# A change to a kernel

A Trainium2 kernel in raw Bass for eight cores. Each change is traced through the code before it is run; then its result is given, and at the end why.

## The inputs

From the reference program:

~~~python
D_MODEL = 2048
BATCH = 4
SEQ = 2048
DEPTH = 1
PLE_DIM = 256
EPS = 1e-6
NEG = -1e30
POOL_WIDTH = D_MODEL // 2
POOL_WINDOWS = (2, 4, 8, 16)
POOL_GROUPS = len(POOL_WINDOWS)
POOL_GROUP_DIM = POOL_WIDTH // POOL_GROUPS
HEAD_DIM = 128
N_HEADS = (D_MODEL // 2) // HEAD_DIM
N_KV_GROUPS = 2
HEADS_PER_GROUP = N_HEADS // N_KV_GROUPS
NSA_WIDTH = N_HEADS * HEAD_DIM
KV_WIDTH = N_KV_GROUPS * HEAD_DIM
N_BRANCH = 3
IN_WIDTH = POOL_WIDTH + NSA_WIDTH + 6 * KV_WIDTH + N_HEADS * N_BRANCH
ATTN_SCALE = HEAD_DIM ** -0.5
CMP_BLOCK = 32
CMP_STRIDE = 16
CMP_HIDDEN = 128
SEL_BLOCK = 64
N_SELECT = 16
SEL_QCHUNK = 32
WINDOW = 512
WIN_QBLOCK = 128
ROPE_THETA = 500000.0
ROPE_DIM = HEAD_DIM // 4
D_FF = -(-8 * D_MODEL // (3 * 256)) * 256
kernel_name = "hymba_pool_nsa_swiglu_ple"
def setup_inputs(seed: int = 0) -> dict:
    key = jax.random.key(seed)
    ks = jax.random.split(key, 24)
    f32 = jnp.float32
    L = DEPTH
    def nrm(k, shape, scale):
        return jax.random.normal(k, shape, f32) * scale
    def gain(k, shape):
        return 1.0 + 0.02 * jax.random.normal(k, shape, f32)
    return {
        'x': jax.random.normal(ks[0], (BATCH, SEQ, D_MODEL), f32),
        'p': jax.random.normal(ks[1], (DEPTH, BATCH, SEQ, PLE_DIM), f32),
        'in_norm_g': gain(ks[2], (L, D_MODEL)),
        'w_in': nrm(ks[3], (L, D_MODEL, IN_WIDTH), D_MODEL ** -0.5),
        'pool_w': nrm(ks[4], (L, POOL_GROUPS, POOL_GROUP_DIM, POOL_GROUP_DIM), POOL_GROUP_DIM ** -0.5),
        'pool_scale': gain(ks[5], (L, POOL_WIDTH)),
        'cmp_k_pe': nrm(ks[6], (L, CMP_BLOCK, HEAD_DIM), 0.02),
        'cmp_k_w1': nrm(ks[7], (L, CMP_BLOCK * HEAD_DIM, CMP_HIDDEN), (CMP_BLOCK * HEAD_DIM) ** -0.5),
        'cmp_k_w2': nrm(ks[8], (L, CMP_HIDDEN, HEAD_DIM), CMP_HIDDEN ** -0.5),
        'cmp_v_pe': nrm(ks[9], (L, CMP_BLOCK, HEAD_DIM), 0.02),
        'cmp_v_w1': nrm(ks[10], (L, CMP_BLOCK * HEAD_DIM, CMP_HIDDEN), (CMP_BLOCK * HEAD_DIM) ** -0.5),
        'cmp_v_w2': nrm(ks[11], (L, CMP_HIDDEN, HEAD_DIM), CMP_HIDDEN ** -0.5),
        'w_out': nrm(ks[12], (L, D_MODEL, D_MODEL), D_MODEL ** -0.5),
        'ffn_norm_g': gain(ks[13], (L, D_MODEL)),
        'w_gate': nrm(ks[14], (L, D_MODEL, D_FF), D_MODEL ** -0.5),
        'w_up': nrm(ks[15], (L, D_MODEL, D_FF), D_MODEL ** -0.5),
        'w_down': nrm(ks[16], (L, D_FF, D_MODEL), D_FF ** -0.5),
        'ple_norm_g': gain(ks[17], (L, D_MODEL)),
        'w_ple_gate': nrm(ks[18], (L, D_MODEL, D_MODEL), D_MODEL ** -0.5),
        'w_ple_proj': nrm(ks[19], (L, PLE_DIM, D_MODEL), PLE_DIM ** -0.5),
        'final_norm_g': gain(ks[20], (D_MODEL,)),
    }
~~~

## The kernel

This version passes the check below. Parts that the changes do not touch are left out, as marked.

~~~python
import numpy as np
from contextlib import ExitStack
import concourse.bass as bass
import concourse.mybir as mybir
from concourse.bass_utils import run_bass_kernel_spmd
F32 = mybir.dt.float32
BF16 = mybir.dt.bfloat16
AF = mybir.ActivationFunctionType
ALU = mybir.AluOpType
BIG = 1.0e30
SCALE = 128.0 ** -0.5
ARENA_BYTES = 212000
X_ORDER = [0, 1, 4, 6, 12, 2, 3, 5, 7, 13, 14, 15, 8, 9, 10, 11]
NQ_FF = [(0, 12), (12, 22), (22, 34), (34, 44)]
class Signal:
# ... lines 16 to 20 left out
    def up(self, point):
        self.n += 1
        self.counts[point] = self.n
        return self.sem, 1
    def landed(self, point):
        self.n += 16
        self.counts[point] = self.n
        return self.sem, 16
    def at(self, point):
        return self.sem, self.counts[point] if self.counted else 1
class Arena:
# ... lines 32 to 34 left out
    def view(self, off, shape, dtype=F32, parts=128):
        shape = list(shape)
        n = int(np.prod(shape))
        nb = n * (2 if dtype == BF16 else 4)
        assert off % 4 == 0 and nb % 4 == 0, (off, nb)
        assert off + nb <= self.nbytes, ("arena overflow", off, nb)
        ap = self.t[0:parts, off // 4:(off + nb) // 4]
        if dtype == BF16:
            ap = ap.bitcast(BF16)
        if len(shape) == 2:
            ap = ap.rearrange("p (a b) -> p a b", a=shape[0])
        elif len(shape) == 3:
            ap = ap.rearrange("p (a b c) -> p a b c", a=shape[0], b=shape[1])
        elif len(shape) == 4:
            ap = ap.rearrange("p (a b c d) -> p a b c d", a=shape[0], b=shape[1], c=shape[2])
        return ap
# ... lines 51 to 63 left out
def plan_projection():
    plan = []
# ... lines 66 to 73 left out
        before = tenant.get(b)
# ... lines 75 to 88 left out
    def step(new=None):
# ... lines 90 to 99 left out
    def proj(kind, lt, extra=()):
        b, before = bank((kind, lt))
# ... lines 102 to 178 left out
        b, before = bank((5, i))
# ... lines 180 to 187 left out
        proj(4, 2 * i + 1, first.pop(0) if i in (3, 5, 6) else [])
    kept = len(plan)
    while begun or moved:
# ... lines 191 to 220 stand in the diff
        for q in range(4):
            for cc in range(2):
                n = (gi * 4 + q) * 2 + cc
# ... lines 224 to 228 left out
    plan = []
# ... lines 230 to 252 left out
    credit = 0.0
    loaded = False
    deferred = []
# ... lines 256 to 262 stand in the diff
                elif f[0] == "c3":
                    on7(f)
                else:
                    plan.append(f)
            plan.append(("A", i, nbank) + steps[i])
# ... lines 268 to 270 left out
        if credit >= 1.0 and len(fill) > 1:
            due = pour()
            credit -= 1.0
# ... lines 274 to 279 stand in the diff
            plan.append(("B", j) + steps[j])
            if si == nst - 1:
                plan.append(("ev", oi, br))
                if br == 2:
# ... lines 284 to 295 left out
    plan = []
# ... lines 297 to 423 left out
def emit(counts, counted):
# ... lines 425 to 431 left out
    wU_d = din("wU", [8, 128, 16 * 128])
# ... lines 433 to 442 left out
    wout_d = din("wout", [4, 128, 16 * 512])
# ... lines 444 to 459 left out
    A = Arena(nc, ARENA_BYTES)
    banks = st.enter_context(nc.psum_tensor("ps", [128, 4096], F32))[:].rearrange("p (b c) -> p b c", b=8)
    ps = [banks[:, i, :] for i in range(8)]
    psb = [p.bitcast(BF16) for p in ps]
    def signal(name):
        return Signal(st.enter_context(nc.semaphore(name)), counts.setdefault(name, {}), counted)
    def flat(ap):
        return ap.rearrange("p a b -> p (a b)")
    CONST_END = 26624
    CC = Carver(A, 0, CONST_END, "const")
    tri = CC.take([3, 128], BF16)
    ident = tri[:, 0, :]
    diag = tri[:, 1, :]
    upst = tri[:, 2, :]
    cvalid = CC.take([1024], BF16)
    Emat = CC.take([16, 128], BF16)
# ... lines 476 to 479 left out
    vb = CC.take([8])
# ... lines 481 to 497 left out
    PC = Carver(A, CONST_END, ARENA_BYTES, "persist")
    Q_OFF = PC.p
    qT = PC.take([2, 8, 4, 128], BF16)
    K_OFF = PC.p
    kall = PC.take([8, 2048], BF16)
    v1 = PC.take([4, 16, 132], BF16)
    YMIX_OFF = PC.p
# ... lines 505 to 509 left out
    SLOT = {"A": T0 + 65536, "B": YMIX_OFF + 16384, "C": Q_OFF}
    END0 = T0 + 65536 + 16384
# ... lines 512 to 531 left out
    kph = kall[:, 4:8].rearrange("p r (l n) -> p r l n", l=16)
    w1 = [A.view(YMIX_OFF + 8192 * i, [32, 128], BF16) for i in range(2)]
    x_, y_, z_ = (hid[:, i, 0:254] for i in range(3))
    wA, wB, wC = (A.view(SLOT[c], [16, 512], BF16) for c in "ABC")
    w_of = {0: wA, 1: wB, 2: wC, 3: wA, 4: wB}
    AC = Carver(A, K_OFF + 16384, K_OFF + 32768, "attn")
    negT = AC.take([4, 128], BF16)
    PTc = AC.take([4, 128], BF16)
    ocmp = [AC.take([4, 128]) for _ in range(2)]
    osel = AC.take([4, 128])
# ... lines 542 to 555 stand in the diff
    wo = [A.view(T0 + 16384 * (1 + q), [16, 512], BF16) for q in range(4)]
    hres = [A.view(CONST_END + m * 4096, [2, 512], F32) for m in range(16)]
    a2T = [A.view(T0 + 16384, [16, 512], BF16), A.view(T0 + 32768, [16, 512], BF16)]
    wgu = [A.view(T0, [16, 256], BF16), A.view(T0 + 8192, [16, 256], BF16),
           A.view(D_END, [16, 256], BF16), A.view(D_END + 8192, [16, 256], BF16)]
    hT = A.view(T0 + 49152, [12, 1024], BF16)
    wdn = [A.view(D_END + 16384, [12, 512], BF16), A.view(T0 + 49152 + 24576, [12, 512], BF16)]
    wdx = A.view(T0, [12, 512], BF16)
# ... lines 564 to 567 left out
    sqL = flat(diagr)
    GF = Carver(A, GF_OFF, GF_OFF + 8192, "gf")
    pT = GF.take([2, 1024], BF16)
    wpp = [GF.take([2, 512], BF16) for _ in range(2)] + [A.view(T0 + 49152 + 32768 + 2048 * i, [2, 512], BF16) for i in range(2)]
    sgt = [A.view(D_END + 28672 + 2048 * i, [512], F32) for i in range(2)]
    wpg = [A.view(D_END, [16, 512], BF16), A.view(T0, [16, 512], BF16),
           A.view(T0 + 49152, [16, 512], BF16), A.view(T0 + 49152 + 16384, [16, 512], BF16)]
    outt = [A.view(D_END + 16384 + 2048 * i, [512], F32) for i in range(6)] + [A.view(D_END + 2048 * i, [512], F32) for i in range(8)]
    og = A.view(T0, [16, 256], F32)
    bcS = A.view(T0 + 16384, [256], F32)
    bcZ = A.view(T0 + 16384 + 1024, [512], F32)
    l_gcol, l_tri, l_idf, l_cos, l_sin, l_invc, l_psc, l_vb, l_selb, l_cval, l_E = (
        signal("l_" + n) for n in "gcol tri idf cos sin invc psc vb selb cval E".split())
    l_xs = [signal(f"l_xs{i}") for i in range(4)]
    l_w = {(c, s): signal(f"l_w{c}{s}") for c in "ABC" for s in range(4)}
    l_pe = [signal(f"l_pe{i}") for i in range(2)]
    l_w1 = [signal(f"l_w1{i}") for i in range(2)]
    l_w2 = [signal(f"l_w2{i}") for i in range(2)]
# ... lines 586 to 591 stand in the diff
    l_gu = [signal(f"l_gu{i}") for i in range(4)]
    l_dn = [signal(f"l_dn{i}") for i in range(2)]
    l_dx = signal("l_dx")
    l_pg = [l_wo[q] for q in range(4)]
    l_pp = [l_wU[q] for q in range(4)]
    d_out = [l_h[k] for k in range(14)]
    d_og = [signal("d_og0"), l_h[14], signal("d_og2"), l_h[15], signal("d_og4"), l_cos]
    pe_grp, pe_tr, pe_st, pe_bc, pe_cb, pe_hid, pe_co = (signal("pe_" + n) for n in "grp tr st bc cb hid co".split())
    pe_s, pe_c1, pe_pv, pe_yt, pe_neg, pe_u, pe_yp = (signal("pe_" + n) for n in "s c1 pv yt neg u yp".split())
    pe_blk, pe_ns, pe_nb = (signal("pe_" + n) for n in "blk ns nb".split())
    a_sq, a_xg, a_ev, a_rt, a_bc, a_cb, a_hid, a_z, a_gate = (signal("a_" + n) for n in "sq xg ev rt bc cb hid z gate".split())
    a_exp, a_yp, a_sq2, a_ns, a_sg, a_gain, a_bcS = (signal("a_" + n) for n in "exp yp sq2 ns sg gain bcS".split())
    a_gz, a_bcZ, p_nz = signal("a_gz"), signal("a_bcZ"), signal("p_nz")
    v_xg, v_acc, v_st, v_rsc, v_dg, v_rt, v_rope, v_ev, v_co = (signal("v_" + n) for n in "xg acc st rsc dg rt rope ev co".split())
    v_rs, v_o1, v_o2, v_c1, v_top, v_sel, v_neg, v_yt, v_u, v_fin = (signal("v_" + n) for n in "rs o1 o2 c1 top sel neg yt u fin".split())
# ... lines 607 to 610 left out
    P2, end_yt, nbank = plan_attention()
# ... lines 612 to 617 left out
    def sync(s):
        def load_x(n):
            s.dma_start(out=flat(xs[n % 4]), in_=xin_d[n]).then_inc(*l_xs[n % 4].landed(n))
        s.dma_start(out=flat(gcol), in_=gcol_d).then_inc(*l_gcol.landed(0))
        for n in range(4):
            load_x(n)
        for step in P1:
# ... lines 625 to 630 left out
            elif step == ("consts", 0):
                s.dma_start(out=ident_f, in_=c_tri_d[:, 0:128]).then_inc(*l_idf.landed(0))
                s.dma_start(out=flat(cos2), in_=c_cos_d).then_inc(*l_cos.landed(0))
                s.dma_start(out=flat(sin2), in_=c_sin_d).then_inc(*l_sin.landed(0))
            elif step == ("consts", 1):
                s.dma_start(out=flat(invc), in_=c_invc_d).then_inc(*l_invc.landed(0))
                s.dma_start(out=pscale, in_=pscale_d).then_inc(*l_psc.landed(0))
                s.dma_start(out=vb, in_=c_vb_d).then_inc(*l_vb.landed(0))
                s.dma_start(out=flat(selbias), in_=c_selbias_d).then_inc(*l_selb.landed(0))
        def load_h(m):
            s.dma_start(out=flat(hres[m]), in_=xT_d[m]).then_inc(*l_h[m].landed("h"))
        score_of = {}
        value_of = {}
        for step in P2:
# ... lines 645 to 653 left out
        s.wait_ge(*pe_pv.at(value_of[0, 2]))
# ... lines 655 to 660 left out
        s.wait_ge(*pe_pv.at(value_of[1, 2]))
# ... lines 662 to 664 left out
        for step in P3:
# ... lines 666 to 671 left out
            elif step[0] == "nx" and step[5] is not None:
# ... lines 673 to 679 left out
                s.dma_start(out=out_d[m][:, t * 512 + c0:t * 512 + c1], in_=outt[b][:, 0:c1 - c0]).then_inc(*d_out[b].landed(("o", base + m)))
            elif step[0] == "tail":
                for gi, (m0, m1) in enumerate(GRP):
# ... lines 683 to 685 left out
                    s.dma_start(out=out_d[m0:m1, :, 768:1024].rearrange("m p t -> p m t"), in_=og[:, m0:m1]).then_inc(*d_og[gi].landed(("og", gi)))
# ... lines 687 to 691 left out
    def gpsimd(p):
        p.memset(ones_f, 1.0).then_inc(*p_one.up(0))
        p.memset(nstt[:, 7, :], 1e-6).then_inc(*p_one.up(1))
        def load_w(slot, key):
            w, src = {"A": wA, "B": wB, "C": wC}[slot], wB_d[key]
            for u in range(4):
                p.dma_start(out=flat(w[:, 4 * u:4 * u + 4, :]), in_=src[:, 2048 * u:2048 * (u + 1)]).then_inc(*l_w[slot, u].landed(key))
        load_w("A", 0)
        p.dma_start(out=flat(tri), in_=c_tri_d).then_inc(*l_tri.landed(0))
        p.memset(v1[:, :, :, 128:132], 1.0).then_inc(*p_v1.up(0))
# ... lines 702 to 706 left out
        for kv, (w1d, w2d, ped) in enumerate([(w1k_d, w2k_d, pek_d), (w1v_d, w2v_d, pev_d)]):
            p.dma_start(out=peT[kv], in_=ped).then_inc(*l_pe[kv].landed(0))
# ... lines 709 to 711 left out
            p.dma_start(out=flat(w1[kv]), in_=w1d).then_inc(*l_w1[kv].landed(0))
            p.dma_start(out=w2[kv], in_=w2d).then_inc(*l_w2[kv].landed(0))
        p.memset(vcmp1, 0.0).then_inc(*p_cmp.up("v"))
        p.memset(kcmpT, 0.0).then_inc(*p_cmp.up("k"))
        for g in range(2):
            p.wait_ge(*p_cmp.at("v"))
            p.dma_start(out=vcmp1[:, g, 129:161], in_=c_overlap_d).then_inc(*l_ovl[g].landed(0))
# ... lines 719 to 724 left out
        p.dma_start(out=cvalid, in_=c_cvalid_d).then_inc(*l_cval.landed(0))
        p.dma_start(out=flat(Emat), in_=c_E_d).then_inc(*l_E.landed(0))
        for step in P1:
            if step[0] == "hid" and step[2] == 1:
                kv = step[1]
                p.wait_ge(*a_hid.at((kv, 1)))
                p.tensor_tensor(out=y_, in0=y_, in1=x_, op=ALU.mult).then_inc(*p_y.up((kv, 0)))
                p.wait_ge(*p_y.at((kv, 0)))
                p.tensor_tensor(out=y_, in0=y_, in1=x_, op=ALU.add).then_inc(*p_y.up((kv, 1)))
            elif step[0] == "gelu":
                kv = step[1]
                p.wait_ge(*a_z.at(kv))
                for g in range(2):
                    p.tensor_tensor(out=geluT[:, 2 * kv + g, 0:127], in0=z_[:, 127 * g:127 * g + 127], in1=x_[:, 127 * g:127 * g + 127], op=ALU.mult).then_inc(*p_gelu.up((kv, g)))
        p.wait_ge(*p_gelu.at((1, 1)))
        p.dma_start(out=flat(wgates), in_=wG_d).then_inc(*l_wg.landed(0))
        p.wait_ge(*pe_hid.at(1))
# ... lines 742 to 750 stand in the diff
                n = step[1]
                gi, q, cc = n // 8, n // 2 % 4, n % 2
                cur = ubuf[n % 2]
                sh = 1
                k = 0
                while sh < 2 << gi:
# ... lines 757 to 762 left out
                    dst = sbuf2[k % 2]
                    p.tensor_tensor(out=dst[:, :, sh:144], in0=cur[:, :, sh:144], in1=cur[:, :, 0:144 - sh], op=ALU.add).then_inc(*p_u.up((n, k)))
                    cur = dst
# ... lines 766 to 774 stand in the diff
                p.wait_ge(*v_o1.at(oi))
                p.tensor_tensor(out=osel, in0=ocmp[oi % 2], in1=osel, op=ALU.add).then_inc(*p_oa.up(oi))
            elif step[0] == "ev":
                oi = step[1]
                p.wait_ge(*p_oa.at(oi))
                p.wait_ge(*v_o2.at(oi))
                if oi >= 2:
                    p.wait_ge(*pe_yt.at(oi - 2))
# ... lines 783 to 789 stand in the diff
            p.dma_start(out=flat(wgu[i]), in_=wg_d[g]).then_inc(*l_gu[i].landed(g))
# ... lines 791 to 796 stand in the diff
        for step in P3:
            if step[0] in ("o", "d", "f"):
                how = step[-1]
                if how is not None and how[1] not in ("first", "last"):
# ... lines 801 to 805 left out
                    if added is not None:
# ... lines 807 to 816 left out
            elif step[0] == "ldd":
# ... lines 818 to 820 left out
                p.dma_start(out=flat(wdn[k % 2]), in_=wd_d[fq * 4 + mq]).then_inc(*l_dn[k % 2].landed(k))
            elif step[0] == "ldx":
                p.wait_ge(*pe_blk.at(step[1] + 1))
                p.dma_start(out=flat(wdx), in_=wd_d[14]).then_inc(*l_dx.landed(0))
            elif step[0] == "pg":
                q, blk = step[1:]
                p.wait_ge(*pe_blk.at(blk + 1 if q == 0 else blk))
                p.dma_start(out=flat(wpp[q]), in_=wpp_d[q]).then_inc(*l_pp[q].landed("pp"))
                p.dma_start(out=flat(wpg[q]), in_=wpg_d[q]).then_inc(*l_pg[q].landed("pg"))
            elif step[0] == "nx" and step[2] == 0 and step[5] is not None and step[4] >= 16 - NPZ:
# ... lines 831 to 835 left out
                p.tensor_tensor(out=outt[b], in0=hres[m][:, 0, :], in1=bcZ, op=ALU.mult).then_inc(*p_nz.up(m))
            elif step[0] == "tail":
                p.wait_ge(*a_bcS.at(0))
                for m in range(NPG):
                    p.tensor_tensor(out=og[:, m], in0=hres[m][:, 1, 256:512], in1=bcS, op=ALU.mult).then_inc(*p_og.up(m))
    def scalar(a):
# ... lines 842 to 852 left out
        def evict(step):
# ... lines 854 to 857 left out
            if kind == 1:
                if lt == 0:
                    a.wait_ge(*p_v1.at(0))
                a.activation(out=v1[:, :, lt, 0:128], in_=p4, func=AF.Copy, scale=rsc[:, lt:lt + 1]).then_inc(*a_ev.up((kind, lt)))
            else:
                if nth >= 6:
                    a.wait_ge(*pe_tr.at(nth - 2))
                a.activation(out=staged(nth), in_=p4, func=AF.Copy, scale=rsc[:, lt:lt + 1]).then_inc(*a_ev.up((kind, lt)))
        for step in P1:
            if step[0] == "prep":
# ... lines 868 to 873 left out
                a.activation(out=xg[:, d, ch * 512:(ch + 1) * 512], in_=xs[n % 4][:, 1, :], func=AF.Copy, scale=gcol[:, 3, d:d + 1]).then_inc(*a_xg.up(n))
# ... lines 875 to 888 left out
            elif step[0] == "hid" and step[2] == 1:
# ... lines 890 to 895 left out
                a.activation(out=x_, in_=ps[7][:, 0:254], func=AF.Identity, bias=cbias[:, kv, 0:1]).then_inc(*a_hid.up((kv, 0)))
                a.wait_ge(*a_hid.at((kv, 0)))
                a.activation(out=y_, in_=x_, func=AF.Square, scale=0.044715 ** 0.5).then_inc(*a_hid.up((kv, 1)))
            elif step[0] == "gelu":
                kv = step[1]
                a.wait_ge(*p_y.at((kv, 1)))
                a.activation(out=z_, in_=y_, func=AF.Sigmoid, scale=1.5957691216057308).then_inc(*a_z.up(kv))
            elif step[0] == "gate":
# ... lines 904 to 906 left out
                a.activation(out=gsig[:, i, :], in_=ps[b][:, 0:24], func=AF.Sigmoid, scale=rsc[:, lt:lt + 1]).then_inc(*a_gate.up(i))
            elif step[0] == "c0":
                a.wait_ge(*pe_s.at(("c", 0)))
                a.activation(out=flat(PTc), in_=ps[7][:], func=AF.Exp, scale=SCALE).then_inc(*a_exp.up(("c", 0)))
        for step in P2:
            if step[0] == "eva":
                evict(step)
            elif step[0] == "c0":
                _, oi, k = step
                a.wait_ge(*pe_s.at(k))
                a.wait_ge(*pe_c1.at((oi - 1, 3)))
                a.activation(out=flat(PTc), in_=ps[k % 2][:], func=AF.Exp, scale=SCALE).then_inc(*a_exp.up(k))
            elif step[0] == "A":
# ... lines 920 to 937 stand in the diff
                a.wait_ge(*pe_yp.at(m))
                if m == 0:
                    a.wait_ge(*l_psc.at(0))
                for dch in range(2):
                    ch = gi * 2 + dch
                    a.activation(out=ymixT[:, ch, q * 256:(q + 1) * 256], in_=ps[6][:, dch * 256:(dch + 1) * 256], func=AF.Copy, scale=pscale[:, ch:ch + 1]).then_inc(*a_yp.up((m, dch)))
        def square(how, n, m, pc):
            if how is None:
# ... lines 946 to 960 left out
        for step in P3:
# ... lines 962 to 984 left out
            elif step[0] == "ns":
# ... lines 986 to 991 left out
                a.activation(out=nstt[:, k, 4:4 + nj], in_=ps[6][:, 0:nj], func=AF.Sqrt, scale=1.0 / 2048, bias=nstt[:, 7, 0:1]).then_inc(*a_ns.up(k))
            elif step[0] == "gain":
                m = step[1]
                a.activation(out=hres[m][:, 1, 256:512], in_=hres[m][:, 1, 256:512], func=AF.Copy, scale=gcol[:, 2, m:m + 1]).then_inc(*a_gain.up(m))
# ... lines 996 to 998 left out
            elif step[0] == "gain0":
                m = step[1]
                a.activation(out=hres[m][:, 0, :], in_=hres[m][:, 0, :], func=AF.Copy, scale=gcol[:, 2, m:m + 1]).then_inc(*a_gz.up(m))
            elif step[0] == "root":
                a.activation(out=nstt[:, 7, 4:5], in_=ones_f[:, 0:1], func=AF.Sqrt)
            elif step[0] == "tail":
                a.wait_ge(*pe_nb.at(6))
                a.activation(out=bcS, in_=ps[nb_last % 6][:, 0:256], func=AF.Copy).then_inc(*a_bcS.up(0))
                for gi, (m0, m1) in enumerate(GRP):
                    if gi % 2 == 0:
# ... lines 1009 to 1012 left out
                        a.dma_start(out=out_d[m0:m1, :, 768:1024].rearrange("m p t -> p m t"), in_=og[:, m0:m1]).then_inc(*d_og[gi].landed(("og", gi)))
# ... lines 1014 to 1017 left out
    def vector(v):
        def rotate(step):
# ... lines 1020 to 1032 left out
            v.scalar_tensor_tensor(out=t1, in0=src[:, :, 0:32], scalar=r1, in1=c2, op0=ALU.mult, op1=ALU.mult).then_inc(*v_rt.up((nth, 0)))
            v.scalar_tensor_tensor(out=t2[:, :, 0:16], in0=src[:, :, 16:32], scalar=r1, in1=sA, op0=ALU.mult, op1=ALU.mult).then_inc(*v_rt.up((nth, 1)))
            v.scalar_tensor_tensor(out=t2[:, :, 16:32], in0=src[:, :, 0:16], scalar=r1, in1=sB, op0=ALU.mult, op1=ALU.mult).then_inc(*v_rt.up((nth, 2)))
            v.wait_ge(*v_rt.at((nth, 2)))
            v.tensor_tensor(out=staged(nth)[:, 0:nh, 0:32], in0=t1, in1=t2, op=ALU.add).then_inc(*v_rope.up(nth))
        def keep(step):
# ... lines 1039 to 1044 left out
            elif kind == 2:
                v.tensor_copy(out=kall[:, 0:4, lt * 128:(lt + 1) * 128], in_=pin).then_inc(*v_ev.up(nth))
            else:
                v.tensor_copy(out=qT[:, kind - 3, lt // 2], in_=pin).then_inc(*v_ev.up(nth))
        for step in P1:
            if step[0] == "prep":
# ... lines 1051 to 1056 left out
                v.tensor_scalar(out=xg[:, d, ch * 512:(ch + 1) * 512], in0=xs[n % 4][:, 0, :], scalar1=gcol[:, 3, d:d + 1], scalar2=None, op0=ALU.mult).then_inc(*v_xg.up(n))
# ... lines 1058 to 1065 left out
            elif step[0] == "stat1":
                ch = step[1]
                v.wait_ge(*pe_st.at(ch))
                v.tensor_scalar(out=stt0[:, ch, 0:4], in0=ps[7][:, 0:4], scalar1=1.0 / 2048, scalar2=1e-6, op0=ALU.mult, op1=ALU.add).then_inc(*v_st.up(ch))
                v.wait_ge(*a_rt.at(ch))
                v.reciprocal(out=rsc[:, 4 * ch:4 * ch + 4], in_=stt0[:, ch, 4:8]).then_inc(*v_rsc.up(ch))
            elif step[0] == "diag":
# ... lines 1073 to 1078 left out
                for j in range(4):
                    v.tensor_scalar(out=diag0[:, j], in0=ident_f, scalar1=rsc[:, 4 * ch + j:4 * ch + j + 1], scalar2=None, op0=ALU.mult).then_inc(*v_dg.up((ch, j)))
# ... lines 1081 to 1092 left out
            elif step[0] == "gate" and step[1] == 7:
                v.wait_ge(*a_gate.at(7))
                v.reciprocal(out=flat(gsig), in_=flat(gsig)).then_inc(*v_rs.up("gates"))
            elif step[0] == "c1":
# ... lines 1097 to 1102 stand in the diff
            elif step[0] == "evb":
                keep(step)
            elif step[0] == "c1":
# ... lines 1106 to 1110 left out
            elif step[0] == "c2":
# ... lines 1112 to 1121 left out
                v.wait_ge(*v_top.at((oi, 2)))
                v.max(out=m16[ii][:, 8:16], in_=impw[ii]).then_inc(*v_top.up((oi, 3)))
                v.wait_ge(*v_top.at((oi, 3)))
# ... lines 1125 to 1130 stand in the diff
                    v.wait_ge(*p_neg.at(0))
                v.wait_ge(*pe_neg.at(oi))
                v.tensor_copy(out=negT[0:32, oi % 8 - 4], in_=psb[7][0:32, 512:640]).then_inc(*v_neg.up(oi))
            elif step[0] == "ev":
                oi, br = step[1:]
                bk = 2 * br
                v.wait_ge(*pe_pv.at(end_of[oi, br]))
                r_ = branch_scale(v, oi, br, [(0, 4, heads(bk, 129, 128, 129))])
                if oi:
                    v.wait_ge(*p_ob.at(oi - 1))
                weigh(v, osel if br == 1 else oloc, heads(bk, 129, 0, 128), r_[:, 1, :]).then_inc(*(v_o1 if br == 1 else v_o2).up(oi))
            elif step[0] == "yt":
                transposed(v, step[1])
            elif step[0] == "u1":
# ... lines 1145 to 1149 left out
                v.tensor_tensor(out=ubuf[n % 2], in0=ps6u, in1=rstdB[:, 2 * q:2 * q + 2, :], op=ALU.mult).then_inc(*v_u.up(n))
            elif step[0] == "fin":
# ... lines 1152 to 1158 left out
                if q == 0:
                    v.scalar_tensor_tensor(out=pl.rearrange("p (a b) -> p a b", a=2), in0=cur[:, :, 16:144], scalar=0.5 / (1 << gi), in1=ubuf[n % 2][:, :, 16:144], op0=ALU.mult, op1=ALU.subtract).then_inc(*v_fin.up((n, 0)))
                    if n == 0:
                        v.wait_ge(*l_invc.at(0))
                    v.tensor_tensor(out=ptmp, in0=cur[:, 0, 16:32], in1=invc[:, gi, :], op=ALU.mult).then_inc(*v_fin.up((n, 1)))
                    v.wait_ge(*v_fin.at((n, 1)))
                    v.tensor_tensor(out=pl[:, 0:16], in0=ptmp, in1=ubuf[n % 2][:, 0, 16:32], op=ALU.subtract).then_inc(*v_fin.up(n))
                else:
                    v.scalar_tensor_tensor(out=pl.rearrange("p (a b) -> p a b", a=2), in0=cur[:, :, 16:144], scalar=0.5 / (1 << gi), in1=ubuf[n % 2][:, :, 16:144], op0=ALU.mult, op1=ALU.subtract).then_inc(*v_fin.up(n))
        for step in P3:
# ... lines 1169 to 1176 left out
            elif step[0] == "g":
# ... lines 1178 to 1180 left out
                v.tensor_tensor(out=hT[:, ci, t * 512:(t + 1) * 512], in0=ps[(n + 1) % 6][:], in1=sgt[ss % 2], op=ALU.mult).then_inc(*v_mul.up(ss))
# ... lines 1182 to 1185 left out
            elif step[0] == "f":
# ... lines 1187 to 1191 left out
                v.tensor_tensor(out=g_, in0=ps[(n + 1) % 6][:, 0:c1 - c0], in1=g_, op=ALU.mult).then_inc(*v_fm.up((gs, 0)))
                v.wait_ge(*v_fm.at((gs, 0)))
                v.tensor_tensor(out=h, in0=g_, in1=h, op=ALU.add).then_inc(*v_add.up(n))
            elif step[0] == "ns":
# ... lines 1196 to 1202 left out
                for j in range(nj):
                    v.tensor_scalar(out=diagr[:, j], in0=ident_f, scalar1=nstt[:, k, 8 + j:9 + j], scalar2=None, op0=ALU.mult).then_inc(*v_nd.up((k, j)))
            elif step[0] == "nx":
# ... lines 1206 to 1221 left out
                v.scalar_tensor_tensor(out=dst, in0=hres[m][:, t, c0:c1], scalar=gcol[:, gi, m:m + 1], in1=ps[7][:, 0:c1 - c0], op0=ALU.mult, op1=ALU.mult).then_inc(*v_nx.up((k, m)))
            elif step[0] == "tail":
                v.wait_ge(*a_bcS.at(0))
                for m in range(NPG, 16):
                    v.scalar_tensor_tensor(out=og[:, m], in0=hres[m][:, 1, 256:512], scalar=gcol[:, 2, m:m + 1], in1=ps[nb_last % 6][:, 0:256], op0=ALU.mult, op1=ALU.mult).then_inc(*v_og.up(m))
# ... lines 1227 to 1230 left out
    def branch_scale(v, oi, br, dens):
# ... lines 1232 to 1235 left out
        for i, (h0, h1, ap) in enumerate(dens):
            over_gate = gsig[:, oi % 8, s0 + 3 * h0:s0 + 3 * h1 - 2:3]
            if h1 - h0 == 4:
                v.scalar_tensor_tensor(out=pairs(r_[:, 0, :]), in0=ap[:, :, :, 0], scalar=1e-30, in1=pairs(over_gate), op0=ALU.add, op1=ALU.mult).then_inc(*v_rs.up((oi, br, i)))
            else:
                v.scalar_tensor_tensor(out=r_[:, 0, h0:h1], in0=ap, scalar=1e-30, in1=over_gate, op0=ALU.add, op1=ALU.mult).then_inc(*v_rs.up((oi, br, i)))
        v.wait_ge(*v_rs.at((oi, br, len(dens) - 1)))
        v.reciprocal(out=r_[:, 1, :], in_=r_[:, 0, :]).then_inc(*v_rs.up((oi, br, "r")))
        v.wait_ge(*v_rs.at((oi, br, "r")))
# ... lines 1245 to 1277 left out
    def transposed(v, oi):
        g, ot = oi // 8, oi % 8
# ... lines 1280 to 1283 left out
    for step in P2:
        if step[0] in ("c1", "ev"):
# ... lines 1286 to 1289 left out
    for i, step in enumerate(P3):
        if step[0] in ("o", "d", "f"):
# ... lines 1292 to 1295 left out
    def tensor(t):
# ... lines 1297 to 1321 left out
        for step in P1:
# ... lines 1323 to 1413 left out
            elif step[0] == "c1":
                t.wait_ge(*a_exp.at(("c", 0)))
# ... lines 1416 to 1421 left out
        def bank_free(k):
            if k >= 2:
                t.wait_ge(*a_exp.at(k - 2))
# ... lines 1425 to 1446 left out
        for step in P2:
# ... lines 1448 to 1453 left out
            elif step[0] == "c1":
                oi = step[1]
                t.wait_ge(*a_exp.at(exp_no[oi]))
# ... lines 1457 to 1462 left out
            elif step[0] == "c3":
# ... lines 1464 to 1466 left out
                t.transpose(out=psb[7][0:32, 512:640], in_=selbf[oi % 2], identity=ident).then_inc(*pe_neg.up(oi))
            elif step[0] == "A":
                _, i, k, oi, br, kt, si, nst = step
# ... lines 1470 to 1476 stand in the diff
                    t.wait_ge(*v_ev.at(copy_no[3, 15]))
                    t.wait_ge(*a_ev.at((1, 15)))
                if chosen and si == 1:
                    t.wait_ge(*v_neg.at(oi))
# ... lines 1481 to 1496 stand in the diff
                    else:
                        bank_left(last_in[2])
                        bank_left(last_in[3])
                elif si == 0:
                    if oi < 15:
                        t.wait_ge(*v_c1.at(compressed_read(oi + 1)))
# ... lines 1503 to 1509 stand in the diff
                transposes(step[1])
            elif step[0] in ("u0", "u1"):
                n = step[1]
                gi, q, cc = n // 8, n // 2 % 4, n % 2
                c = gi * 2 + cc
                h = 8 if step[0] == "u1" else 0
# ... lines 1516 to 1524 stand in the diff
                m, before = step[1:]
                gi, q = m // 4, m % 4
# ... lines 1527 to 1530 left out
                for dch in range(2):
                    for cc in range(2):
                        mm = t.matmul(ps[6][:, dch * 256:(dch + 1) * 256], lhsT=poolw[:, gi, cc, dch * 128:(dch + 1) * 128], rhs=pooled[m % 2][:, cc, :], start=(cc == 0 and dch == 0), stop=(cc == 1), skip_group_check=True)
                mm.then_inc(*pe_yp.up(m))
        left = {}
        def block_bank(n):
# ... lines 1537 to 1546 left out
            elif n < 2:
                t.wait_ge(*a_exp.at(nbank - 2 + (n - nbank) % 2))
# ... lines 1549 to 1554 left out
        for step in P3:
# ... lines 1556 to 1558 left out
            elif step[0] == "o":
# ... lines 1560 to 1562 left out
                if q not in seen:
                    seen.add(q)
                    t.wait_ge(*l_wo[q].at("wo"))
# ... lines 1566 to 1572 left out
            elif step[0] == "g":
# ... lines 1574 to 1577 left out
                for w_, b in ((i, n), (i + 1, n + 1)):
# ... lines 1579 to 1582 left out
                    for dc in range(16):
                        if ("a", tt) not in seen:
                            t.wait_ge(*v_nx.at((tt, dc)))
# ... lines 1586 to 1607 left out
            elif step[0] == "f":
# ... lines 1609 to 1625 left out
                for dc in range(16):
                    if ("f", tt) not in seen:
                        t.wait_ge(*v_nx.at((2 + tt, dc)))
# ... lines 1629 to 1659 left out
    def compressed_scores(t, oi, b):
        g, ot = oi // 8, oi % 8
# ... lines 1662 to 1664 left out
    def compressed_values(t, oi):
        for r in range(4):
            b, c0 = cmp_at(oi, r)
            t.matmul(ps[b][:, c0:c0 + 161], lhsT=PTc[:, r, :], rhs=vcmp1[:, oi // 8, 0:161], start=(r in ((0, 3) if oi == 0 else (0, 2))), stop=True, skip_group_check=True).then_inc(*pe_c1.up((oi, r)))
# ... lines 1669 to 1673 left out
    for step in P1:
# ... lines 1675 to 1678 left out
            last_in[step[2]] = (5, step[1])
        elif step[0] == "evb" and step[3] == 1 and ("c1", 0) not in last_in:
            copied6 = step[4]
# ... lines 1682 to 1687 stand in the diff
    ss = None
    order = {}
    for step in P3:
# ... lines 1691 to 1694 left out
        if step[0] in ("o", "d", "f") and step[-1] is not None:
            pc = step[5]
            how = step[-1]
            for piece in ((2, 3) if pc == 1 else (pc,)):
                o = order.setdefault(piece, [None, None])
# ... lines 1700 to 1719 left out
def _consts(th):
# ... lines 1721 to 1746 left out
    for kt in range(16):
        E[2 * kt + k // 64, kt, k] = 30000.0
    ident = np.eye(128, dtype=f32)
    diag = (k[:, None] <= k[None, :]).astype(f32)
    upst = (k[:, None] > k[None, :]).astype(f32)
    vb = np.full((128, 8), 0.0 if th == 1 else -30000.0, f32)
# ... lines 1753 to 1767 left out
def _prep_shared(w_in, pool_w, pool_scale, cmp_k_pe, cmp_k_w1, cmp_k_w2, cmp_v_pe, cmp_v_w1, cmp_v_w2, w_out,
# ... lines 1769 to 1784 left out
    wo = np.concatenate([w_out[0][:, m * 128:(m + 1) * 128] for m in X_ORDER], 1)
# ... lines 1786 to 1832 left out
~~~

## The check

Each version is built for the chip and then run in the instruction-level simulator with its race detector on. The run must end, and the outputs must be finite and agree with the reference within bounds. A version can fail by a data race, a semaphore race, a deadlock, NaN or inf, wrong values, a read of memory that it has not written, or a refusal by the build. The simulator fills memory that was never written with NaN and refuses most reads of bytes that still belong to an earlier tile.

## Change 1, to the kernel above

~~~diff
--- before.py
+++ after.py
@@ -191,30 +191,30 @@
         step()
     return plan[:kept], plan[kept:]
 FRATE = 80.0 / 150.0
-AHEAD = 3
+AHEAD = 5
+def cut(step):
+    oi, br, kt, si, nst = step
+    ltq = 2 * (oi % 8) + 1
+    return 1 if kt == ltq else 2 if br == 2 and kt == ltq - 4 else 0
 def plan_attention():
     steps = []
-    extra = []
+    at = {}
     for oi in range(16):
         ot = oi % 8
         ltq = 2 * ot + 1
         w0 = max(0, ltq - 4)
         ntot = ltq + 1 + (ltq + 1 - w0)
-        at = {}
         if oi + 1 < 16:
             nxt = [("c0", oi + 1), ("c1", oi + 1), ("c1b", oi + 1)]
             if (oi + 1) % 8 >= 4:
                 nxt += [("c2", oi + 1), ("c3", oi + 1)]
             for k, f in enumerate(nxt):
-                at.setdefault((0, min(6, 3 + ot), min(6, 3 + ot), 8, ntot - 3)[k], []).append(f)
-        n = 0
+                at.setdefault(len(steps) + (2 if ot == 1 else 0, min(8, 5 + ot), min(8, 5 + ot), 8, ntot - 3)[k], []).append(f)
         for br in (1, 2):
             kts = list(range(0 if br == 1 else w0, ltq + 1))
             kts = [ltq] + kts[:-1] if len(kts) > 2 else kts
             for si, kt in enumerate(kts):
                 steps.append((oi, br, kt, si, len(kts)))
-                extra.append(at.get(n, []))
-                n += 1
     fill = []
     waiting = []
     for gi in range(4):
@@ -256,7 +256,7 @@
     nbank = 0
     for i in range(len(steps) + AHEAD):
         if i < len(steps):
-            for f in extra[i]:
+            for f in at.get(i, []):
                 if f[0] == "c0":
                     plan.append(f + (nbank,))
                     nbank += 1
@@ -274,6 +274,9 @@
         if len(fill) <= 1 and not loaded:
             plan.append(("wo",))
             loaded = True
+        j = i - 2
+        if 0 <= j < len(steps) and cut(steps[j]):
+            plan.append(("M", j, cut(steps[j])))
         j = i - AHEAD
         if j >= 0:
             oi, br, kt, si, nst = steps[j]
@@ -542,14 +545,14 @@
     oloc = AC.take([4, 128])
     obf = [AC.take([4, 128], BF16) for _ in range(2)]
     poolw = AC.take([4, 2, 256], BF16)
-    PT = [A.view(END0 + 1024 * i, [4, 128], BF16) for i in range(4)]
+    PT = [A.view(END0 + 1024 * i, [4, 128], BF16) for i in range(-4, 4)]
     HID_OFF = GF_OFF + 4608
     ubuf = [A.view(HID_OFF + 1152 * i, [2, 144]) for i in range(2)]
     wgates = A.view(HID_OFF + 2304, [16, 24], BF16)
     sbuf2 = [A.view(8192, [2, 144]), A.view(8192 + 1152, [2, 144])]
     ptmp = A.view(8192 + 2304, [16])
     pooled = [A.view(8192 + 2304 + 64, [2, 256], BF16), A.view(W2_OFF, [2, 256], BF16)]
-    Uc = [A.view(SLOT["A"] + 4096 * i, [16, 128], BF16) for i in range(4)]
+    Uc = [A.view(SLOT["A"] + 4096 * i, [16, 128], BF16) for i in range(3)]
     xg8 = xg.rearrange("p d (a b) -> p d a b", a=8)
     ps6u = ps[6][:, 0:288].rearrange("p (a b) -> p a b", a=2)
     D_END = CONST_END + 65536
@@ -586,6 +589,7 @@
     l_ovl = [signal(f"l_ovl{i}") for i in range(2)]
     l_wg, l_pw = signal("l_wg"), signal("l_pw")
     l_wU = [signal(f"l_wU{i}") for i in range(4)]
+    v_cut, v_line = signal("v_cut"), signal("v_line")
     l_wo = [signal(f"l_wo{i}") for i in range(4)]
     l_pT = signal("l_pT")
     l_h = [l_xs[m] if m < 4 else signal(f"l_h{m}") for m in range(16)]
@@ -742,9 +746,9 @@
         p.dma_start(out=poolw.rearrange("p a b c -> p (a b c)"), in_=poolw_d).then_inc(*l_pw.landed(0))
         p.memset(flat(negT), 0.0).then_inc(*p_neg.up(0))
         def load_u(c):
-            p.dma_start(out=flat(Uc[c % 4]), in_=wU_d[c]).then_inc(*l_wU[c % 4].landed(c))
+            p.dma_start(out=flat(Uc[c % 3]), in_=wU_d[c]).then_inc(*l_wU[c % 3].landed(c))
         p.wait_ge(*pe_grp.at((3, 15)))
-        for c in range(4):
+        for c in range(3):
             load_u(c)
         for step in P2:
             if step[0] == "u1":
@@ -766,9 +770,9 @@
                     sh *= 2
                     k += 1
                 c = gi * 2 + cc
-                if q == 3 and c < 4:
+                if q == 3 and c < 5:
                     p.wait_ge(*pe_u.at(n))
-                    load_u(c + 4)
+                    load_u(c + 3)
             elif step[0] == "ev" and step[2] == 1:
                 oi = step[1]
                 p.wait_ge(*v_c1.at(("o", oi)))
@@ -783,7 +787,7 @@
                 p.tensor_tensor(out=obf[oi % 2], in0=osel, in1=oloc, op=ALU.add).then_inc(*p_ob.up(oi))
             elif step[0] == "wo":
                 p.wait_ge(*pe_u.at(31))
-                for q in range(4):
+                for q in range(3):
                     p.dma_start(out=flat(wo[q]), in_=wout_d[q]).then_inc(*l_wo[q].landed("wo"))
         def load_gu(g):
             i = (g % 2) * 2
@@ -791,6 +795,8 @@
             p.dma_start(out=flat(wgu[i + 1]), in_=wu_d[g]).then_inc(*l_gu[i + 1].landed(g))
         p.wait_ge(*v_fin.at(31))
         p.wait_ge(*v_sel.at(15))
+        p.wait_ge(*pe_pv.at(max(exp_of)))
+        p.dma_start(out=flat(wo[3]), in_=wout_d[3]).then_inc(*l_wo[3].landed("wo"))
         p.dma_start(out=flat(pT), in_=pT_d).then_inc(*l_pT.landed(0))
         load_gu(0)
         added = None
@@ -920,18 +926,18 @@
                 _, i, k, oi, br, kt, si, nst = step
                 first = kt == 0 and not (br == 1 and oi % 8 >= 4)
                 a.wait_ge(*pe_s.at(k))
-                if i >= 4:
-                    a.wait_ge(*pe_pv.at(i - 4))
-                elif i == 0:
+                if i >= 8:
+                    a.wait_ge(*pe_pv.at(i - 8))
+                elif i == 4:
                     a.wait_ge(*pe_tr.at(45))
-                elif i == 2:
+                elif i == 6:
                     a.wait_ge(*v_rope.at(47))
                 if first:
                     if i < 2:
                         a.wait_ge(*l_vb.at(0))
-                    a.activation(out=PT[i % 4].rearrange("p r t -> p (r t)"), in_=ps[k % 2][:], func=AF.Exp, scale=SCALE, bias=vb[:, 0:1]).then_inc(*a_exp.up(k))
+                    a.activation(out=PT[i % 8].rearrange("p r t -> p (r t)"), in_=ps[k % 2][:], func=AF.Exp, scale=SCALE, bias=vb[:, 0:1]).then_inc(*a_exp.up(k))
                 else:
-                    a.activation(out=PT[i % 4].rearrange("p r t -> p (r t)"), in_=ps[k % 2][:], func=AF.Exp, scale=SCALE).then_inc(*a_exp.up(k))
+                    a.activation(out=PT[i % 8].rearrange("p r t -> p (r t)"), in_=ps[k % 2][:], func=AF.Exp, scale=SCALE).then_inc(*a_exp.up(k))
             elif step[0] == "yp":
                 m = step[1]
                 gi, q = m // 4, m % 4
@@ -1097,6 +1103,7 @@
                 scale_compressed(v, 0)
             elif step[0] == "c1b":
                 weigh_compressed(v, 0)
+        v.tensor_scalar(out=tri[:, 1:3, :], in0=tri[:, 1:3, :], scalar1=0.0, scalar2=3.0e38, op0=ALU.is_ge, op1=ALU.mult).then_inc(*v_line.up(0))
         for step in P2:
             if step[0] == "eva":
                 rotate(step)
@@ -1125,6 +1132,12 @@
                 v.tensor_scalar(out=m16[ii][:, 15:16], in0=m16[ii][:, 15:16], scalar1=-1.0e29, scalar2=None, op0=ALU.max).then_inc(*v_top.up((oi, 4)))
                 v.wait_ge(*v_top.at((oi, 4)))
                 v.tensor_scalar(out=selbf[ii], in0=impb[ii], scalar1=m16[ii][:, 15:16], scalar2=1.0, op0=ALU.is_ge, op1=ALU.subtract).then_inc(*v_sel.up(oi))
+            elif step[0] == "M":
+                i = step[1]
+                v.wait_ge(*a_exp.at(exp_of[i]))
+                v.wait_ge(*v_line.at(0))
+                m = tri[:, step[2], :]
+                v.tensor_tensor(out=PT[i % 8], in0=PT[i % 8], in1=m.unsqueeze(1).to_broadcast([128, 4, 128]), op=ALU.min).then_inc(*v_cut.up(i))
             elif step[0] == "c3":
                 oi = step[1]
                 if oi == 4:
@@ -1470,7 +1483,6 @@
                 g, ot = oi // 8, oi % 8
                 ltq = 2 * ot + 1
                 row = (0 if br == 1 else 2) + g
-                m = diag if kt == ltq else upst if br == 2 and kt == ltq - 4 else None
                 chosen = br == 1 and ot >= 4 and kt < ltq
                 if i == 0:
                     t.wait_ge(*v_ev.at(copy_no[2, 15]))
@@ -1481,16 +1493,17 @@
                     if oi == 4:
                         t.wait_ge(*l_E.at(0))
                 bank_free(k)
-                mm = t.matmul(ps[k % 2][:], lhsT=kall[:, row, kt * 128:(kt + 1) * 128], rhs=qT[:, g, ot].rearrange("p r t -> p (r t)"), start=True, stop=(m is None and not chosen))
+                mm = t.matmul(ps[k % 2][:], lhsT=kall[:, row, kt * 128:(kt + 1) * 128], rhs=qT[:, g, ot].rearrange("p r t -> p (r t)"), start=True, stop=not chosen)
                 if chosen:
-                    mm = t.matmul(ps[k % 2][:].rearrange("p (r t) -> p r t", r=4), lhsT=Emat[:, kt, :], rhs=negT[:, ot - 4].unsqueeze(1).to_broadcast([128, 4, 128]), start=False, stop=(m is None))
-                if m is not None:
-                    mm = t.matmul(ps[k % 2][:].rearrange("p (r t) -> p r t", r=4), lhsT=ident, rhs=m.unsqueeze(1).to_broadcast([128, 4, 128]), start=False, stop=True)
+                    mm = t.matmul(ps[k % 2][:].rearrange("p (r t) -> p r t", r=4), lhsT=Emat[:, kt, :], rhs=negT[:, ot - 4].unsqueeze(1).to_broadcast([128, 4, 128]), start=False, stop=True)
                 mm.then_inc(*pe_s.up(k))
             elif step[0] == "B":
                 _, i, oi, br, kt, si, nst = step
                 vk = (0 if br == 1 else 2) + oi // 8
-                t.wait_ge(*a_exp.at(exp_of[i]))
+                if i in masked:
+                    t.wait_ge(*v_cut.at(i))
+                else:
+                    t.wait_ge(*a_exp.at(exp_of[i]))
                 if si == 0 and br == 1:
                     if oi:
                         t.wait_ge(*v_o1.at(oi - 1))
@@ -1503,7 +1516,7 @@
                     else:
                         t.wait_ge(*v_o2.at(14))
                 for r in range(4):
-                    mm = t.matmul(ps[2 * br + r // 2][:, 129 * (r % 2):129 * (r % 2) + 129], lhsT=PT[i % 4][:, r, :], rhs=v1[:, vk, kt, 0:129], start=(si == 0 and r % 2 == 0), stop=(si == nst - 1), skip_group_check=True)
+                    mm = t.matmul(ps[2 * br + r // 2][:, 129 * (r % 2):129 * (r % 2) + 129], lhsT=PT[i % 8][:, r, :], rhs=v1[:, vk, kt, 0:129], start=(si == 0 and r % 2 == 0), stop=(si == nst - 1), skip_group_check=True)
                 mm.then_inc(*pe_pv.up(i))
             elif step[0] == "yt":
                 left7(step[2])
@@ -1516,9 +1529,9 @@
                 if h == 0:
                     left6(step[2])
                     if q == 0:
-                        t.wait_ge(*l_wU[c % 4].at(c))
+                        t.wait_ge(*l_wU[c % 3].at(c))
                 for dc in range(h, h + 8):
-                    mm = t.matmul(ps6u, lhsT=Uc[c % 4][:, dc, :], rhs=xg8[:, dc, 2 * q:2 * q + 2, 112:256], start=(dc == 0), stop=(dc == 15))
+                    mm = t.matmul(ps6u, lhsT=Uc[c % 3][:, dc, :], rhs=xg8[:, dc, 2 * q:2 * q + 2, 112:256], start=(dc == 0), stop=(dc == 15))
                 if h:
                     mm.then_inc(*pe_u.up(n))
             elif step[0] == "yp":
@@ -1682,6 +1695,7 @@
         elif step[0] == "c1":
             last_in["c1", 0] = copied6
     exp_of = {step[1]: step[2] for step in P2 if step[0] == "A"}
+    masked = {step[1] for step in P2 if step[0] == "M"}
     exp_no = {step[1]: step[2] for step in P2 if step[0] == "c0"}
     hidden = {}
     summed = {}
~~~

### Trace

1. Hunks in order.
   - `AHEAD` goes from 3 to 5, and `cut` is new. Prefetch items move to `at`, keyed by absolute step. `("M", j, kind)` is planned two steps after A.
   - `PT` grows to 8 tiles starting at `END0 - 4096`, and `Uc` shrinks to 3. `v_cut` and `v_line` are new.
   - gpsimd loads U modulo 3, and `wo[3]` moves after P2.
   - ACT uses `PT[i % 8]` with waits at 4, 6 and 8.
   - Vector rewrites `tri[:, 1:3]` and performs M with `min`.
   - PE drops the mask matmul, B waits on `v_cut` for masked steps, and `masked` is built.

2. Space. `SLOT["A"]` is `T0 + 65536` and `END0` is 16384 above it. `PT[0..3]` therefore occupy slot A + 12288..16384, the bytes of the old `Uc[3]`; `PT[4..7]` are the old four tiles. `Uc[0..2]` end at +12288, so nothing grows and no Uc tile meets a PT tile.

3. Does `PT[0]` overwrite `wA` while the projection reads it? ACT first executes `a.wait_ge(*pe_s.at(k))`. That increment sits on a PE matmul issued after P1, and kind 3 is the last user of `wA`. The Trainium skill's TensorE page states that matmuls complete in program order, so the reads are over.

4. Do `PT[4..7]` still wait for the staging bytes at END0? Formerly tile 0 waited for `pe_tr.at(45)` and tile 2 for `v_rope.at(47)`. The same addresses are now tiles 4 and 6, first written at i=4 and i=6, exactly where those waits now stand. From i=8, `pe_pv.at(i - 8)` frees the tile: i=8 reuses `PT[0]` after B 0, i=100 reuses `PT[4]` after B 92. That last reader uses `i % 8` as well.

5. U weights. The preload is c=0,1,2 after `pe_grp (3,15)`. With n=(gi*4+q)*2+cc, c=0 ends at n=6; `load_u(3)` goes to slot 0 after `pe_u.at(6)`, and c=3 is first needed at n=9. c=1 ends at n=7 and loads 4, needed at 16. c=2 ends at 14 and loads 5, needed at 17. c=4 ends at 23 and loads 7, needed at 25. `c < 5` stops at 7. Every load follows the last read of its slot, and only one load per semaphore is outstanding. `l_pp` still uses `l_wU[3]`, whose count is recorded from its own `landed`.

6. `wo[3]` is `T0 + 65536`..`END0`: all three Uc and `PT[0..3]`. The "wo" step has waited for `pe_u.at(31)` on the same queue, and the new `pe_pv.at(max(exp_of))` is the last B. B itself followed its exp or its cut, so ACT and Vector writes are ordered too. `wo[0..2]` cover only `T0 + 16384`..`T0 + 65536`, as before. PE waits on `l_wo[q].at("wo")` before reading. gpsimd has passed all P2 work by then, so no cycle arises.

7. Prefetch positions. `len(steps)` is taken before oi's steps are appended, so it is oi's start. The last `ev` of oi-1 comes at start-1+5 = start+4. `c1(oi+1)` comes at start+5 for ot=0, +6 for ot=1, +7 for ot=2, +8 later, always after it. The first br 2 B of oi, which waits on `compressed_read(oi + 1)`, comes at start+ltq+1+5: 7, 9, 11, and so on, always after c1.
   For ot=0 there are 4 steps, so c1 falls at the next head's step 1. The next c0 has offset 2 there (`2 if ot == 1`), so `pe_c1.at((oi - 1, 3))` is already issued earlier on PE. For ot=3, c1, c1b and c2 share offset 8 in list order, and c3 lands at 13-3=10, before the chosen A at the next head.

8. Can M deadlock? At i=1 (oi 0, kt 1=ltq), A is planned in iteration 1, M in 3 and B in 6. M waits for an exp planned earlier, B for a cut planned earlier, and A's exp for a B planned three iterations earlier. Each queue follows one plan, so these waits point backwards. At the end, the last step len-1 has M at iteration len+1, inside `len(steps) + AHEAD`.

9. Mask values. The old path added `m` to raw scores through `ident`, so an allowed entry must have been zero and a blocked one hugely negative; the building line is left out. `is_ge 0` then `mult 3.0e38` gives 3e38 or 0, and negative zero also compares as not less. 3e38 stays finite in bf16. `min(exp, 3e38)` keeps the value and `min(exp, 0)` gives 0. Blocked scores are now exponentiated before clipping; unit-scale q and k keep them finite. Orientation matches: an identity product yields `m[key, query]`, the layout of `PT`. Indices 1 and 2 are diag and upst; `kt == ltq - 4` is odd, so it never meets the kt=0 bias.

10. Does Vector read `tri` before its DMA landed? The new `tensor_scalar` has no `l_tri` wait of its own. Vector has, however, run P1, including `scale_compressed(v, 0)` and `evb` copies that consume PE products. PE transposes use `ident`, part of the same single `tri` DMA, so PE must have waited for its full count. The wait lines themselves are left out, but the consumed transposes and compressed values carry the order. The rewritten bytes exclude `ident`; the printed P2 readers of diag and upst are removed. M then waits for `v_line`, as the skill's warning on same-engine read-after-write requires.

11. M's operands: bf16 SBUF tensors, all from partition 0, with a zero-step broadcast as one input, and output on in0's exact pattern. The skill's in-place hazard concerns partially overlapping single-source copies; `tensor_tensor` has no 2-port mode. Both inputs start in the same quadrant, so the hang clause does not apply.

12. PE without the mask matmul: unmasked and diagonal tiles stop on the first matmul, and chosen tiles stop on the Emat matmul. `chosen` requires `kt < ltq` in branch 1, so no chosen tile also needed a mask. `bank_free` still waits for `a_exp(k-2)`, since M touches no PSUM.

13. Name order: `exp_of` and `masked` are assigned after the engine functions. `tensor` already reads `last_in` and `exp_of` that way, so it runs later; whether gpsimd is deferred likewise is in lines left out, though `vector` reads `end_of`, filled only further down.

14. Nothing printed leads to a failure. The riskiest new access is the in-place rewrite of `tri`, closed through PE's use of `ident` and Vector's waits on PE; next is `PT[0..3]` in the old slot A, closed by `pe_s` and by the `pe_pv` wait before `wo[3]`. The forecast is a pass, with remaining doubt in the hidden waits.

Verdict before the run: it passes the check (chance of passing: 80 in 100).

### Result

The version passed the check.

## Why change 1 passed

A near version deadlocked:

~~~text
DeadlockException: Deadlock detected!
simulate(): machine quiescent with 5 timeline(s) still parked — deadlock:
  Core 0: DVE waits for PE, PE waits for DVE.
  Core 0: DVE is stuck at I-14032 (EventSemaphore, just before kernel.py:1256): pe_c1 (Sem178) is 8 and must be >= 12. PE I-2932 (Matmult, kernel.py:1685) would add 1, but comes 1 instruction after I-2931, where PE is stuck; 55 more instructions would add to it.
  Core 0: PE is stuck at I-2931 (EventSemaphore, just before kernel.py:1685): v_o2 (Sem217) is 0 and must be >= 1. DVE I-14044 (TensorTensor, kernel.py:1264) would add 1, but comes 12 instructions after I-14032, where DVE is stuck; 15 more instructions would add to it.
[cut]
~~~

From that version to this one:

~~~diff
--- before.py
+++ after.py
@@ -199,5 +199,5 @@
 def plan_attention():
     steps = []
-    extra = []
+    at = {}
     for oi in range(16):
         ot = oi % 8
@@ -205,5 +205,4 @@
         w0 = max(0, ltq - 4)
         ntot = ltq + 1 + (ltq + 1 - w0)
-        at = {}
         if oi + 1 < 16:
             nxt = [("c0", oi + 1), ("c1", oi + 1), ("c1b", oi + 1)]
@@ -211,6 +210,5 @@
                 nxt += [("c2", oi + 1), ("c3", oi + 1)]
             for k, f in enumerate(nxt):
-                at.setdefault((0, min(6, 3 + ot), min(6, 3 + ot), 8, ntot - 3)[k], []).append(f)
-        n = 0
+                at.setdefault(len(steps) + (2 if ot == 1 else 0, min(8, 5 + ot), min(8, 5 + ot), 8, ntot - 3)[k], []).append(f)
         for br in (1, 2):
             kts = list(range(0 if br == 1 else w0, ltq + 1))
@@ -218,6 +216,4 @@
             for si, kt in enumerate(kts):
                 steps.append((oi, br, kt, si, len(kts)))
-                extra.append(at.get(n, []))
-                n += 1
     fill = []
     waiting = []
@@ -261,5 +257,5 @@
     for i in range(len(steps) + AHEAD):
         if i < len(steps):
-            for f in extra[i]:
+            for f in at.get(i, []):
                 if f[0] == "c0":
                     plan.append(f + (nbank,))
~~~

The riskiest spot is where the next head's compressed step is planned. With `AHEAD = 5`, head oi-1's last `ev` falls at iteration start-1+5 = start+4 of head oi. Extras are appended before `B` and `ev` within an iteration, so `c1` needs a later iteration.

The near version kept `min(6, 3 + ot)`. Head 0 has 4 steps, so head 1 starts at 4 and `c1` for head 2 lands at 4+4 = 8, the iteration of `("ev", 0, 2)`, and ahead of it.

The message fits. DVE waits for `pe_c1` 12 (four per head, so head 2) while it is 8. PE, before the matmul that would raise it, waits for `v_o2` 1 (head 0). The DVE instruction that adds it, I-14044, stands 12 after I-14032. The PE wait on `v_o2` is in left-out lines.

Now `min(8, 5 + ot)` gives 5, 6, 7, 8, always above 4. Offset 5 exceeds a four-step head, so `at` is keyed by `len(steps) + ...` and read with `at.get(i, [])`; the per-head `extra.append(at.get(n, []))` would have dropped it. In the original kernel `AHEAD = 3` put that `ev` at start+2, below 3. The rule comes from the code: queues run in plan order, so a wait must not point at a step that its own queue reaches only after waiting for something that comes behind this wait.

On a chip. No chip run of this version is shown, and a pass in the simulator leaves that open.

The trace in hindsight. The deciding step is 7: it recounts the last `ev` at start+4 and `c1` at +5, +6, +7, +8, though it does not name the `v_o2` wait that makes the order matter, which is left out.

Step 5 is false at "c=4 ends at 23": (2*4+3)*2+0 = 22. Its conclusion stands, since chunk 7 is first needed at 25.

Steps 9 (mask values, score size), 10 (who waits for `tri`) and 13 (`exp_of`, `masked` and `end_of` filled before use) rested on left-out lines or a guess. The pass settles them for this run in the simulator only.

To carry over. When the lag of a software-pipelined plan grows, recompute for the shortest heads whether each prefetched step still comes after the lagged step its waits depend on, and whether its index still falls inside the list that carries it.
